# A change to a kernel

A Trainium2 kernel in raw Bass. Each change is traced through the code before it is run; then its result is given, and at the end why.

## The inputs

From the reference program:

~~~python
D_MODEL = 2048
BATCH = 1
SEQ = 256
DEPTH = 1
NSA_HEADS = 16
NSA_KV_GROUPS = 4
NSA_HEAD_DIM = 128
CMP_BLOCK = 32
CMP_STRIDE = 16
SEL_BLOCK = 64
SEL_TOPK = 16
WINDOW = 512
Q_BLOCK = 128
ROPE_THETA = 10000.0
FORCED_SCORE = 1.0e4
SSM_EXPAND = 2
SSM_D_INNER = SSM_EXPAND * D_MODEL
SSM_HEAD_DIM = 64
SSM_HEADS = SSM_D_INNER // SSM_HEAD_DIM
SSM_GROUPS = 8
SSM_STATE = 128
CONV_WIDTH = 4
SSD_CHUNK = 128
XBC_W = SSM_D_INNER + 2 * SSM_GROUPS * SSM_STATE
D_FF = 4 * D_MODEL
EPS = 1e-6
NEG_INF = -1e30
TINY = 1e-30
Q_W = NSA_HEADS * NSA_HEAD_DIM
KV_W = NSA_KV_GROUPS * NSA_HEAD_DIM
NSA_GATE_W = 3 * NSA_HEADS
IN_SIZES = (Q_W, KV_W, KV_W, KV_W, KV_W, KV_W, KV_W, NSA_GATE_W,
            SSM_D_INNER, XBC_W, SSM_HEADS, 2 * D_MODEL)
IN_W = sum(IN_SIZES)
kernel_name = "nsa_mamba2_gated_hybrid_block"
~~~

The reference program's inputs, by name, type and shape:

~~~text
x: float32 [1, 256, 2048]
positions: int32 [1, 256]
norm_mix_w: float32 [1, 2048]
w_in: float32 [1, 2048, 19568]
cmp_pos_k: float32 [1, 32, 128]
cmp_pos_v: float32 [1, 32, 128]
cmp_k_w1: float32 [1, 4096, 128]
cmp_k_w2: float32 [1, 128, 128]
cmp_v_w1: float32 [1, 4096, 128]
cmp_v_w2: float32 [1, 128, 128]
conv_w: float32 [1, 4, 6144]
conv_b: float32 [1, 6144]
dt_bias: float32 [1, 64]
a_log: float32 [1, 64]
ssm_d: float32 [1, 64]
ssm_norm_w: float32 [1, 4096]
w_proj_nsa: float32 [1, 2048, 2048]
w_proj_ssm: float32 [1, 4096, 2048]
w_out: float32 [1, 2048, 2048]
norm_mlp_w: float32 [1, 2048]
w_up: float32 [1, 2048, 8192]
w_down: float32 [1, 8192, 2048]
norm_final_w: float32 [2048]
~~~

## The kernel

This version passes the check below. Parts that the changes do not touch are left out, as marked.

~~~python
from contextlib import ExitStack
import numpy as np
import concourse.bass as bass
from concourse import mybir
F32 = mybir.dt.float32
F32R = mybir.dt.float32r
BF16 = mybir.dt.bfloat16
I32 = mybir.dt.int32
ALU = mybir.AluOpType
ACT = mybir.ActivationFunctionType
AX = mybir.AxisListType
ds = bass.ds
# ... lines 13 to 68 left out
def build(nc, a, out):
    ctx = ExitStack()
    with ctx:
        def sb(name, shape, dt=F32, c=ctx):
            return c.enter_context(nc.sbuf_tensor(name, shape, dt))
        def sem(name):
            return ctx.enter_context(nc.semaphore(name))
# ... lines 76 to 90 left out
        XR = sb("XR", [P, 2, NC])
# ... lines 92 to 105 left out
        RSX = sb("RSX", [P, 4])
# ... lines 107 to 138 left out
        s_rx = sem("norm_factor_of_x_ready")
        s_cva = sem("conv_tiles_copied")
        s_cvp = sem("conv_taps_added")
        s_ang = sem("angles_ready")
        s_sin = sem("sines_ready")
        s_dts = sem("dt_steps_dve")
        s_dta = sem("dt_steps_act")
        s_acs = sem("cumulative_sums")
        s_rope = sem("rotated")
        s_xp = sem("compression_blocks_ready")
        s_cmp = sem("compression_halves_multiplied")
        s_cpa = sem("first_compression_half_copied")
        s_cpd = sem("second_compression_half_copied")
        s_hid = sem("compression_products")
        s_hta = sem("compression_tanh")
        s_hs = sem("compression_hidden_ready")
        s_kcr = sem("compressed_key_rotated")
        s_vcd = sem("compressed_values_copied")
        s_stage = sem("attention_operands_staged")
        s_sc = sem("scores_ready")
        s_nm = sem("maxima_ready")
        s_ex = sem("exponentials_ready")
        s_rs = sem("branch_factors_ready")
        s_p = sem("probabilities_scaled")
        s_pb = sem("probability_blocks_turned")
        s_ps = sem("probability_blocks_spread")
        s_bb = sem("bc_blocks_turned")
        s_bsp = sem("bc_blocks_spread")
        s_gt = sem("gate_tanh_ready")
        s_cw = sem("conv_weights_staged")
        s_ct = sem("conv_tanh_done")
        s_xs = sem("conv_output_ready")
        s_pg = sem("scan_operands_staged")
        s_xb = sem("conv_blocks_turned")
        s_xsp = sem("conv_blocks_spread")
        s_xt = sem("token_rows_copied")
        s_xd = sem("scan_inputs_ready")
        s_xdd = sem("skip_term_ready")
        s_cb = sem("cb_products")
        s_cbc = sem("cb_copied")
        s_att = sem("cumulative_sums_transposed")
        s_atc = sem("cumulative_rows_copied")
        s_ato = sem("cumulative_rows_stored")
        s_row = sem("cumulative_rows_spread")
        s_na = sem("column_sums_staged")
        s_dx = sem("decay_ready")
        s_w = sem("scan_weights_ready")
        s_st = sem("state_product")
        s_stc = sem("state_copied")
        s_y0 = sem("first_chunk_product")
        s_y0d = sem("first_chunk_read")
        s_yc = sem("channel_products_ready")
        s_yt = sem("channel_products_copied")
# ... lines 192 to 197 stand in the diff
        s_e3d = sem("y_read_by_dve")
        s_hr = sem("residual_landed")
        s_tb = sem("blocks_turned")
        s_sp = [sem(f"turned_blocks_spread{n}") for n in range(2)]
        s_hw = sem("residual_weighted")
        s_l0 = sem("last_rows_multiplied")
        s_la = sem("last_rows_added")
        s_fr = sem("final_rsqrt_ready")
        s_fin = [[sem(f"output_ready{t}{n}") for n in range(2)] for t in range(2)]
        s_wf = sem("final_weights_landed")
        s_out = sem("output_stored")
        w_in = a["w_in"].rearrange("(k p) c -> p k c", p=P)
        def load_group(sp, C, j, w, k0, c0):
            sl = j % RING
            if not (isinstance(C, int) and 8 * C + j < RING):
                sp.wait_ge(s_lo, 8 * C + j - RING + 1)
            sp.dma_start(raw[:, sl, :, :], w[:, ds(k0 + 2 * j, 2), ds(c0, NC)]).then_inc(s_raw[sl], 16)
        def load_chunk(sp, C, w, k0, c0):
            for j in range(8):
                load_group(sp, C, j, w, k0, c0)
        def split_hi(act, C, j):
            sl = j % RING
            act.wait_ge(s_raw[sl], 16 * (2 * C + j // RING + 1))
            if not (isinstance(C, int) and 8 * C + j < RING):
                act.wait_ge(s_mm, 8 * C + j - RING + 1)
            act.activation(hi[:, sl, :, :], raw[:, sl, :, :], ACT.Copy).then_inc(s_hi, 1)
        def split_lo(dve, C, j):
            sl = j % RING
            dve.wait_ge(s_hi, 8 * C + j + 1)
            dve.tensor_tensor(lo[:, sl, :, :], raw[:, sl, :, :], hi[:, sl, :, :].bitcast(F32),
                              ALU.subtract).then_inc(s_lo, 1)
        def slots(eng, split, C, n, hooks, last=False):
            for s in range(n):
                g = s + LEAD
                if not (last and g >= n):
                    split(eng, C + g // 8, g % 8)
                for h in hooks.get(s, ()):
                    h()
        def mm_chunk(pe, C, par, Lh, Ll, hooks, s0=0, need=None, n=NC):
            if not (isinstance(C, int) and C < 2):
                pe.wait_ge(s_acc, C - 1)
            for j in range(8):
                for (se, v) in (need or {}).get(j, ()):
                    pe.wait_ge(se, v)
                mm_group(pe, 8 * C + j, par, j, Lh, Ll, n)
                for h in hooks.get(s0 + j, ()):
                    h()
        def mm_group(pe, g, par, j, Lh, Ll, n=NC):
            sl = g % RING if isinstance(g, int) else j % RING
            pe.wait_ge(s_lo, g + 1)
            for kk in range(2):
                k = 2 * j + kk
                for t in range(2):
                    o = acc[par][t][:, 0:n]
# ... lines 252 to 257 left out
        def mm_rows(pe, g, par, j, t, Lh, Ll):
            sl = g % RING
            pe.wait_ge(s_lo, g + 1)
            for kk in range(2):
                k = 2 * j + kk
                o, xh, xl = acc[par][t][:, :], Lh[:, k, t * P:(t + 1) * P], Ll[:, k, t * P:(t + 1) * P]
# ... lines 264 to 273 left out
        def pe_turn(pe, e, src, ready=(), banks=None, sm=None):
            if banks is None:
# ... lines 276 to 285 left out
        def act_split_t(act, e, Lh, k0, wc=None, banks=None, sm=None, done=None, halves=(0, 1)):
            for b in halves:
                act.wait_ge(sm or s_tr, 2 * e + b + 1)
                for c in range(2):
# ... lines 290 to 294 left out
                    x = act.activation(o, src, ACT.Copy, scale=wc[:, ct:ct + 1] if wc is not None else 1.0)
                x.then_inc(done or s_tra, 1)
        def dve_split_t(dve, e, Lh, Ll, k0, wc=None, banks=None, sa=None, done=None, halves=(0, 1)):
            for b in halves:
                dve.wait_ge(sa or s_tra, 2 * e + b + 1)
                for c in range(2):
# ... lines 301 to 307 left out
                    if wc is None:
# ... lines 309 to 322 left out
        def spread(n, ct=None):
            v = TSS[n % 2].rearrange("p (a m j) -> p m a j", a=4, j=32)
            return v if ct is None else v[:, 2 * ct:2 * ct + 2, :, :]
        def tokens(L, k0, n=4):
            return L[:, k0:k0 + n, :].rearrange("p c (t a j) -> p (c t) a j", t=2, a=4)
        def act_split_s(act, n, Lh, k0, wc=None, later=0):
            act.wait_ge(s_sp[n % 2], 64 * (n // 2 + 1) + later)
            if wc is None:
# ... lines 331 to 335 left out
        def dve_split_s(dve, n, e, Lh, Ll, k0, wc=None):
            dve.wait_ge(s_tra, 2 * e + 2)
            if wc is None:
# ... lines 339 to 409 left out
        flat_xr = XR[:, :, :].rearrange("p t n -> p (t n)")
# ... lines 411 to 417 left out
        ZT = sb("ZT", [P, 2, NC], c=post)
# ... lines 419 to 428 left out
        MG = (Y, XR)
        PT = XDT
        XS = XC.rearrange("p a s -> p (a s)")
        ZR = XR
# ... lines 433 to 503 left out
        def _(pool):
            def rms(n, width, o):
# ... lines 506 to 508 left out
                pool.tensor_scalar(VV[:, 0:2], VV[:, 0:2], EPS, None, ALU.add)
# ... lines 510 to 530 left out
            pool.tensor_tensor(FOLD[:, :], identf[:, 0:NG * NCMP], identf[:, 64:64 + NG * NCMP], ALU.add)
# ... lines 532 to 562 left out
                    pool.dma_start(w1v[n][:, :, :].rearrange("p t n -> p (t n)").rearrange("p (i h) -> p i h", i=CMP)[:, i0:i1, :],
                                   a[w].rearrange("(i d) h -> d i h", d=P)[:, i0:i1, :]).then_inc(s_w1[n], 16)
            pool.wait_ge(s_hid, 1)
            pool.dma_start(SMG, w_in[:, :, NG0:NG0 + 3 * NH]).then_inc(s_smw, 16)
            pool.dma_start(SMD, w_in[:, :, DT0:DT0 + SH]).then_inc(s_smw, 16)
            pool.wait_ge(s_atc, 1)
            pool.dma_start(acs_rows.rearrange("(h l) -> h l", h=SH), ACST).then_inc(s_ato, 16)
            def stage_conv(m, tile):
                pool.wait_ge(s_cvp, m + 1)
                taps = COLS[:, CCW:CCW + 192].rearrange("p (i t) -> p i t", i=4)
                pool.tensor_copy(CWs[:, 0:4, :], taps[:, :, ds(tile, 4)]).then_inc(s_cw, 1)
                pool.tensor_copy(CWs[:, 4, :], COLS[:, ds(tile + CCB, 4)]).then_inc(s_cw, 1)
            pool.wait_ge(s_kcr, 2)
            pool.wait_ge(s_vcd, 1)
            pool.wait_ge(s_acc, C_AT)
            def spread_probs(n):
                pool.wait_ge(s_pb, n + 1)
                if n:
                    pool.wait_ge(s_tr, 2 * (E_AT + EPV + PER_AT * ((n - 1) // 4) + (n - 1) % 4) + 2)
                for a in range(4):
                    pool.dma_start(PTS[n // 4][:, S * a:S * (a + 1)],
                                   PBT[n][32 * a:32 * (a + 1), :].rearrange("i (b n) -> i b n", b=4)).then_inc(s_ps, 16)
            def spread_bc(i):
                pool.wait_ge(s_bb, i + 1)
                for a in range(4):
                    pool.dma_start(flat_xr[:, S * a:S * (a + 1)],
                                   flat_y[32 * a:32 * (a + 1), :].rearrange("i (b n) -> i b n", b=4)).then_inc(s_bsp, 16)
            for i in range(NG):
                if i:
                    pool.wait_ge(s_tr, 2 * (E_AT + EPV + PER_AT * (i - 1) + 3) + 2)
                else:
                    pool.wait_ge(s_tr, 2 * E_AT)
                    pool.wait_ge(s_tra, 2 * E_AT)
                    pool.wait_ge(s_trd, E_AT)
                for kt in range(2):
                    for b in range(2):
                        pool.tensor_copy(VSs[:, kt, b, :], V_(kt, b)[:, HD * i:HD * (i + 1)]).then_inc(s_stage, 1)
                pool.tensor_copy(VCs[0:NCMP, :], VCB[:, i, :]).then_inc(s_stage, 1)
                stage_conv(i, 32 + 4 * i)
                if i < 3:
                    spread_bc(i)
                for r in range(4):
                    spread_probs(4 * i + r)
            def stage_scan(g):
                pool.wait_ge(s_e3d, g + 1)
                pool.tensor_copy(NWs[:, :], COLS[:, ds(4 * g + CSN, 4)]).then_inc(s_pg, 1)
            def load_rows(g):
                if not (isinstance(g, int) and g == 0):
                    pool.wait_ge(s_ey, g)
                pool.tensor_copy(NAs[:, :, :], ACS[:, :, ds(8 * g, 8)]).then_inc(s_na, 1)
                pool.dma_start(W[:, :, :, :].rearrange("p h c l -> p (h c l)"),
                               acs_rows[ds(8 * S * g, 8 * S)].partition_broadcast(P)).then_inc(s_row, 16)
            def spread_rows(t):
# ... lines 616 to 621 stand in the diff
                    pool.tensor_tensor(heads8(XD[:, t, :]), heads8(XTOK[:, t, :]),
                                       DBC[:, 8 * g:8 * g + 8].unsqueeze(2).broadcast_to([P, 8, SH]),
                                       ALU.mult).then_inc(s_xdd, 1)
            pool.wait_ge(s_trd, E_X0)
            pool.wait_ge(s_tra, 2 * E_X0)
# ... lines 627 to 632 stand in the diff
                rms(2 + 2 * t, NC, RS[:, 0:2])
                spread_rows(t)
# ... lines 635 to 640 stand in the diff
            for t in range(2):
                pool.dma_start(H[:, t, :], x_rows[:, t, :]).then_inc(s_hr, 16)
            for n in range(4):
                spread_blocks(pool, n, E_PB2 + max(n - 1, 0))
            pool.dma_start(GA[:, 0, :], a["norm_final_w"].partition_broadcast(P)).then_inc(s_wf, 16)
            for n in range(4):
                spread_blocks(pool, 4 + n, E_WO + n - 1)
            pool.wait_ge(s_v, 1)
            pool.tensor_tensor(RS[:, 2:4], VV[:, 0:2], mhalf[:, 0:2], ALU.pow).then_inc(s_pow, 1)
            for n in range(16):
                spread_blocks(pool, 8 + n, E_MLP + n - 1)
            for t in range(2):
                pool.wait_ge(s_v, t + 2)
                pool.tensor_tensor(RS[:, t:t + 1], VV[:, t:t + 1], mhalf[:, 0:1], ALU.pow).then_inc(s_fr, 1)
        @block.tensor
        def _(pe):
            pe.wait_ge(s_const, 1)
            pe.wait_ge(s_nw, 16)
            pe.transpose(X6[:, 0:16], NAT[0:16, 4, :], identf[0:16, 0:16]).then_inc(s_colp, 1)
            def turn_x(n):
                free = [(s_tra, 2 * n - 2), (s_trd, n - 1)] if n > 1 else []
                pe_turn(pe, E_U + n, GA[:, :, NC * n:NC * (n + 1)], [(s_x[n], 16)] + free, banks=UB[n % 2], sm=s_tr)
            def small(q):
                pe.wait_ge(s_sml, 2)
                o = X7[0:SMALL, 0:S]
                for k in range(4 * q, 4 * q + 4):
                    wh, wl = LBh[:, k, 0:SMALL], LBl[:, k, 0:SMALL]
                    pe.matmul(o, wh, LAh[:, k, :], start=(k == 0), stop=False)
                    pe.matmul(o, wh, LAl[:, k, :], start=False, stop=False)
                    x = pe.matmul(o, wl, LAh[:, k, :], start=False, stop=(k == KT - 1))
                if q == 3:
                    x.then_inc(s_smm, 1)
            def turn_columns():
                pe.wait_ge(s_small, 16 * N_SMALL)
                pe.wait_ge(s_colc, 1)
                for n, (r, c) in enumerate(((96, 16), (96, 112), (96, 208), (64, 304))):
                    x = pe.transpose(X6[:, c:c + r], NAT[0:r, n, :], identf[0:r, 0:r])
                x.then_inc(s_colp, 1)
            def turn_small():
                pe.wait_ge(s_smt, 1)
                pe.wait_ge(s_vcd, 1)
                for t in range(2):
                    x = pe.transpose(X6[:, SMALL * t:SMALL * (t + 1)], SMT[:, t * P:(t + 1) * P],
                                     identf[0:SMALL, 0:SMALL])
                x.then_inc(s_smt, 1)
            def cumsum():
                pe.wait_ge(s_dts, 2)
                da = DA[:, :, :].rearrange("p t h -> p (t h)")
                pe.wait_ge(s_colc, 2)
                pe.matmul(X6[:, 0:P], tri[:, :], da, start=True, stop=True)
                pe.matmul(X6[:, P:2 * P], ones[:, :], da, start=True, stop=True).then_inc(s_acs, 1)
            def compress(n):
# ... lines 693 to 729 left out
            mm_chunk(pe, C_VC, 1, LAh, LAl, {0: [turn_columns], 2: [lambda: pe_turn(pe, E_KC, XR, [(s_acc, C_KC + 1)])],
                                             6: [lambda: compress(0)], 7: [lambda: compress_fold(0)]})
            mm_chunk(pe, C_KS, 0, LAh, LAl, {1: [compress_k2],
                                             2: [lambda: pe_turn(pe, E_VC, XR, [(s_acc, C_VC + 1)])],
# ... lines 734 to 779 left out
            for i in range(0, NG):
# ... lines 781 to 783 left out
                if i == 3:
                    late.setdefault(SL_BC[i] % 32, []).append(lambda C=C, e=e: pe_turn(pe, e + EBC, XR, [(s_acc, C + 2)]))
# ... lines 786 to 856 left out
            def scan_iteration(C, par, e, g=None):
                hooks = scan_hooks(g) if g is not None else {}
                hooks[8] = hooks.get(8, []) + [lambda: pe_turn(pe, e, XR, [(s_acc, C + 1)])]
                for k in range(2):
                    mm_chunk(pe, C + k, (par + k) % 2, LAh, LAl, {s - 8 * k: v for s, v in hooks.items() if s // 8 == k})
# ... lines 862 to 871 left out
            for s, (c, j) in enumerate(PAIR):
# ... lines 873 to 877 left out
                for h in hooks.get(s, ()):
# ... lines 879 to 883 left out
            def mm_last(C, par):
                pe.wait_ge(s_acc, C - 1)
                for j in range(4):
                    mm_group(pe, 8 * C + j, par, j, LAh, LAl)
                for j in range(4, 8):
                    x = mm_rows(pe, 8 * C + j, par, j, 0, LAh, LAl)
                x.then_inc(s_l0, 1)
                for j in range(4, 8):
                    x = mm_rows(pe, 8 * C + j, par, j, 1, LAh, LAl)
# ... lines 893 to 903 left out
        def _(act):
            def take(C, par, o, n=NC, func=ACT.Copy, scale=RSX[:, 0:1]):
                act.wait_ge(s_mm, 8 * C + 8)
                act.activation(o, acc[par][0][:, 0:n], func, scale=scale).then_inc(s_xa, 1)
# ... lines 908 to 968 left out
            def take_kc():
                act.wait_ge(s_rx, 1)
                take(C_KC, 0, XR[:, 0, :])
            slots(act, split_hi, C_KC, 8, {2: [lambda: split_x(3)], 3: [lambda: squares_of_x(0)], 4: [lambda: squares_of_x(1)],
                                           7: [take_kc]})
            slots(act, split_hi, C_VC, 8, {2: [lambda: copy_t(E_KC, KV[:, 0:2, :])], 5: [sines], 6: [lambda: first_half(0)], 7: [lambda: take(C_VC, 1, XR[:, 0, :]), lambda: hidden(0, 1)]})
            slots(act, split_hi, C_KS, 8, {2: [lambda: copy_t(E_VC, KV[:, 0:2, :])], 6: [lambda: first_half(1)], 7: [lambda: take(C_KS, 0, XR[:, 0, :]), lambda: hidden(1, 4)]})
            slots(act, split_hi, C_VS, 8, {0: [small_hi], 2: [lambda: copy_t(E_KS, key_cols(0, 0))],
                                           7: [lambda: take(C_VS, 1, V_(0, 0)), copy_small]})
            slots(act, split_hi, C_KW, 8, {1: [gates_dt], 2: [softplus], 7: [lambda: take(C_KW, 0, XR[:, 0, :])]})
            slots(act, split_hi, C_VW, 8, {0: [decay_ends, copy_cumsums], 2: [lambda: copy_t(E_KW, key_cols(1, 0))],
                                           7: [lambda: take(C_VW, 1, V_(0, 1))]})
# ... lines 981 to 1024 left out
            def gate_first(C, par, G, c0):
                take(C, par, G[:, 0, ds(c0, NC)], func=ACT.Tanh, scale=RSX[:, 2:3])
# ... lines 1027 to 1032 left out
            for i in range(NG):
                C, e = C_AT + 4 * i, E_AT + PER_AT * i
                hk, late = late, {}
                for s, f in ((7, lambda C=C: take(C, C_AT % 2, XR[:, 0, :])),
                             (SL_Q, lambda e=e: copy_t(e + EQ, QT(0, 2).rearrange("p (a s) -> p a s", a=2))),
                             (15, lambda C=C: take(C + 1, (C_AT + 1) % 2, XR[:, 0, :])),
# ... lines 1039 to 1042 left out
                             (31, lambda C=C, i=i: gate_first(C + 3, (C_AT + 1) % 2, GB, NC * i)),
                             (31, lambda C=C, i=i: gate_second(C + 3, GB, NC * i))):
                    h = hk if s < 32 else late
                    h[s % 32] = h.get(s % 32, []) + [f]
                for r in range(4):
                    n, s0 = 4 * i + r, SL_S[i][r]
                    for s, f in ((s0 + A_EXP, lambda n=n: exps(n)), (s0 + A_MUL, lambda n=n: scale_probs(n)),
                                 (s0 + A_PV, lambda n=n, e=e, r=r, i=i: head_out(n, e + EPV + r))):
                        h = hk if s < 32 else late
                        h[s % 32] = h.get(s % 32, []) + [f]
                slots(act, split_hi, C, 32, hk)
            for i in range(2):
                slots(act, split_hi, C_PA + 2 * i, 16, {} if i else late)
            def take_z(C, par, t):
                take(C, par, ZR[:, 0, :])
                act.wait_ge(s_acc, C + 1)
                act.activation(ZT[:, :, :], ZR[:, :, :], ACT.Tanh, scale=0.5).then_inc(s_zt, 1)
            def token_rows(g):
                act.wait_ge(s_xsp, 64 * g + 64)
                v = XS.rearrange("p (a t c i) -> p t c a i", a=4, t=2, c=4)
                for t in range(2):
                    x = act.activation(XTOK[:, t, :].rearrange("p (c a i) -> p c a i", c=4, a=4), v[:, t, :, :, :], ACT.Copy)
                x.then_inc(s_xt, 1)
            def scan_exp(g, c):
                act.wait_ge(s_na, g + 1)
                act.wait_ge(s_row, 16 * g + 16)
                for h in range(8):
                    act.activation(W[:, h, c, :], W[:, h, c, :], ACT.Relu, bias=NAs[:, c, h:h + 1], scale=-1.0)
                act.drain()
                act.activation(W[:, :, c, :], W[:, :, c, :], ACT.Exp, scale=-1.0).then_inc(s_dx, 1)
            def scan_state(g):
                act.wait_ge(s_st, g + 1)
                act.activation(ST[:, :], X7[:, :], ACT.Copy).then_inc(s_stc, 1)
            def scan_squares(g):
                act.wait_ge(s_yg, g + 1)
                for t in range(2):
                    act.activation(ZT[:, t, :], Y[:, t, :], ACT.Square, accum_out=SS[:, t:t + 1]).then_inc(s_ss, 1)
            def scan_norm(g):
                act.wait_ge(s_pow, g + 3)
                for t in range(2):
                    x = act.activation(Y[:, t, :], Y[:, t, :], ACT.Copy, scale=RS[:, t:t + 1])
                act.drain().then_inc(s_yn, 1)
            def scan_split(g, k0):
                act.wait_ge(s_pg, g + 1)
                act_split_t(act, g, LBh, k0, NWs, banks=(X6, X7), sm=s_e3, done=s_e3a)
            def scan_hooks(g, k0):
                hooks = {1: [lambda: token_rows(g), lambda: scan_exp(g, 0)], 2: [lambda: scan_exp(g, 1)], 4: [lambda: scan_state(g)]}
                if g == 7:
                    hooks.update({7: [lambda: scan_squares(g)], 8: [lambda: scan_norm(g)], 10: [lambda: scan_split(g, k0)]})
                else:
                    hooks.update({5: [lambda: copy_channels(2 * g + 1)], 7: [lambda: copy_channels(2 * g + 2)], 9: [lambda: scan_squares(g)],
                                  10: [lambda: scan_norm(g)], 12: [lambda: scan_split(g, k0)]})
                return hooks
# ... lines 1096 to 1104 stand in the diff
                slots(act, split_hi, C, 16, hk)
            scan_iteration(C_X0, C_X0 % 2, E_X0, 4)
            for i in range(4):
                scan_iteration(C_L1 + 2 * i, C_L1 % 2, E_L1 + i, 5 + i, i, 4 * i)
            with act.Fori(0, 2) as i:
                slots(act, split_hi, C_PB1 + 2 * i, 16, {})
            for i in range(3):
                scan_iteration(C_L2 + 2 * i, C_L2 % 2, E_L2 + i, 9 + i, i + 4, 4 * i)
            hk = scan_hooks(7, 12)
            slots(act, split_hi, C_PB2, 16, hk)
            slots(act, split_hi, C_PB2 + 2, 8, {3: [lambda: act_split_s(act, 0, LAh, 0)], 6: [lambda: act_split_s(act, 1, LAh, 4)]})
            slots(act, split_hi, C_PB2 + 3, 8, {5: [lambda: act_split_s(act, 2, LAh, 8)]})
            def residual_squares(C, n):
                act.wait_ge(s_acc, C + 1)
                for t in range(2):
                    act.activation(XC[:, 2 * t:2 * t + 2, :].rearrange("p a s -> p (a s)"), H[:, t, NC * n:NC * (n + 1)],
                                   ACT.Square, accum_out=SS2[:, t, n:n + 1]).then_inc(s_ss, 1)
            for n in range(4):
                w = COLS[:, CN2 + 4 * n - 4:CN2 + 4 * n]
                slots(act, split_hi, C_WO + n, 8,
                      {4 + (n > 0): [lambda: act_split_s(act, n + 3, LBh, 4 * n - 4, w) if n else act_split_s(act, 3, LAh, 12)], 7: [lambda: residual_squares(C_WO + n, n)]})
            def first_rows(C, par):
                act.wait_ge(s_pow, 11)
                take(C, par, XR[:, 0, :], func=ACT.Relu, scale=RS[:, 2:3])
            def mlp(i, last=False, first=False):
                C, e = C_MLP + 8 * i, E_MLP + 4 * i
                hk = {}
                for k in range(4):
                    hk[8 * k + 7] = [lambda k=k: first_rows(C + k, (C_MLP + k) % 2)]
                    hk[8 * k + 11] = [lambda k=k: act_split_s(act, 8 + k, LAh, 4 * k, later=128 * i)]
                    if last and k < 3:
                        hk[8 * k + 39] = [lambda k=k: residual_squares(C + 4 + k, k)]
                if first:
                    hk[4] = [lambda: act_split_s(act, 7, LBh, 12, COLS[:, CN2 + 12:CN2 + 16])]
                slots(act, split_hi, C, 64, hk, last)
            mlp(0, first=True)
            with act.Fori(1, 3) as i:
                mlp(i)
            mlp(3, last=True)
            for t in range(2):
                act.wait_ge(s_la, t + 1)
                act.activation(XC[:, 2 * t:2 * t + 2, :].rearrange("p a s -> p (a s)"), H[:, t, 3 * NC:4 * NC],
                               ACT.Square, accum_out=SS2[:, t, 3:4]).then_inc(s_ss, 1)
                act.wait_ge(s_hw, t + 4)
                act.wait_ge(s_fr, t + 1)
                act.activation(GB[:, t, PART[t][1]], GB[:, t, PART[t][1]], ACT.Copy, scale=RS[:, t:t + 1]).then_inc(s_fin[t][1], 1)
            act.wait_ge(s_fin[1][1], 1)
            act.dma_start(out_rows[:, 1, PART[1][1]], GB[:, 1, PART[1][1]]).then_inc(s_out, 16)
        @block.vector
        def _(dve):
            def take(C, par, o, xa, n=NC):
                dve.wait_ge(s_xa, xa)
                dve.tensor_scalar(o, acc[par][1][:, 0:n], RSX[:, 1:2], None, ALU.mult).then_inc(s_acc, 1)
# ... lines 1158 to 1161 left out
            def rope():
# ... lines 1163 to 1166 left out
                dve.tensor_tensor(hv(Y[:, :, :]), hv(XR[:, :, :]), cos, ALU.mult)
                for o, i_ in ((0, 64), (64, 0)):
                    sin = TAB[:, 0, 0:2, o:o + 64].unsqueeze(2).broadcast_to([P, 2, 4, 64])
                    dve.tensor_tensor(hv(T2)[:, :, :, o:o + 64], hv(XR[:, :, :])[:, :, :, i_:i_ + 64], sin, ALU.mult)
                dve.drain()
                dve.tensor_tensor(Y[:, :, :], Y[:, :, :], T2, ALU.add).then_inc(s_rope, 1)
# ... lines 1173 to 1203 left out
            def reduce_angles(f):
                steps = [(KK, ANG, 1.0 / two_pi, 0.25 * f), (KK, KK, 1.0, 12582912.0), (KK, KK, 1.0, -12582912.0)]
                for o, i_, m, ad in steps:
                    dve.drain()
                    dve.tensor_scalar(o[:, :, :], i_[:, :, :], m, ad, ALU.mult, ALU.add)
                r = RR[:, f, :, :]
                for prev, c in ((ANG[:, :, :], c1), (r, c2), (r, c3)):
                    dve.drain()
                    dve.scalar_tensor_tensor(r, KK[:, :, :], -c, prev, ALU.mult, ALU.add)
                dve.drain()
                dve.tensor_scalar(r, r, 0.5 * np.pi * f, None, ALU.add)
# ... lines 1215 to 1218 left out
            def gates_dt():
# ... lines 1220 to 1223 left out
                dve.tensor_tensor(TM[:, 0, :, :], raw_dt, ROWS[:, 0, :].unsqueeze(1).broadcast_to([P, 2, SH]), ALU.add)
# ... lines 1225 to 1228 left out
            def softplus():
                dve.wait_ge(s_dta, 1)
                g = SM[:, :, 0:3 * NH].rearrange("p t (h b) -> p t h b", b=3)
                for o, i_ in ((GR[:, :, 0:2], g[:, 1, :, 1:3]), (GR[:, :, 2:4], g[:, 0, :, 1:3]),
                              (GR[:, :, 4:5], g[:, 0, :, 0:1]), (GR[:, :, 5:6], g[:, 1, :, 0:1])):
                    dve.tensor_scalar(o, i_, 0.5, 0.5, ALU.mult, ALU.add)
                dve.wait_ge(s_dta, 4)
                x0, d, e, ln, m = (TM[:, k, :, :] for k in range(5))
                dve.tensor_scalar(d, e, 1.0, None, ALU.add)
                dve.drain()
                dve.tensor_scalar(d, d, -1.0, None, ALU.add)
# ... lines 1240 to 1242 left out
                dve.tensor_tensor(d, d, m, ALU.add)
                dve.tensor_tensor(ln, ln, m, ALU.add)
# ... lines 1245 to 1251 left out
                dve.scalar_tensor_tensor(DT[:, :, :], x0, 0.0, ln, ALU.max, ALU.add)
# ... lines 1253 to 1260 left out
            def blocks(n, e, c):
# ... lines 1262 to 1265 left out
                for h in range(2):
                    x = dve.tensor_tensor(XP[:, STR * h:STR * (h + 1), :, :].rearrange("p i g j -> p g j i"), q[:, :, h:h + NCMP, :],
                                          COLS[:, c + STR * h:c + STR * (h + 1)].unsqueeze(1).unsqueeze(1).broadcast_to([P, NG, NCMP, STR]),
                                          ALU.add)
# ... lines 1270 to 1273 left out
            def hidden(n):
                dve.wait_ge(s_hta, n + 1)
                dve.scalar_tensor_tensor(HS[:, :], HT[:, :], 1.0, X7[:, 0:NG * NCMP], ALU.add, ALU.mult).then_inc(s_hs, 1)
            def key_rope():
# ... lines 1278 to 1286 left out
                dve.tensor_tensor(KCN[:, 0, :], KCN[:, 0, :], KCN[:, 1, :], ALU.add).then_inc(s_kcr, 1)
# ... lines 1288 to 1293 left out
            def take_rope(C, par, xa):
                take(C, par, XR[:, 1, :], xa)
# ... lines 1296 to 1301 left out
            def take_kc():
                dve.wait_ge(s_rx, 1)
                take(C_KC, 0, XR[:, 1, :], C_KC + 1)
            slots(dve, split_lo, C_KC, 8, {2: [lambda: split_x(3)], 7: [take_kc]})
            slots(dve, split_lo, C_VC, 8, {1: [columns, angles, lambda: reduce_angles(0)], 2: [lambda: blocks(0, E_KC, CPK)],
                                           3: [lambda: reduce_angles(1)], 6: [lambda: second_half(0)], 7: [lambda: take(C_VC, 1, XR[:, 1, :], C_VC + 1), lambda: hidden(0)]})
# ... lines 1308 to 1310 left out
            slots(dve, split_lo, C_VS, 8, {1: [small_lo], 2: [value_copy, lambda: copy_t(E_KS, key_cols(0, 2))],
                                           7: [lambda: take(C_VS, 1, V_(1, 0), C_VS + 1)]})
            slots(dve, split_lo, C_KW, 8, {1: [gates_dt], 3: [softplus], 6: [cumsums], 7: [lambda: take_rope(C_KW, 0, C_KW + 1)]})
            slots(dve, split_lo, C_VW, 8, {2: [lambda: copy_t(E_KW, key_cols(1, 2))],
                                           7: [lambda: take(C_VW, 1, V_(1, 1), C_VW + 1)]})
            def maxima(n):
# ... lines 1317 to 1319 left out
                dve.tensor_tensor(SCB[:, :, :], X7[:, S:S + 2 * NCMP].rearrange("p (t j) -> p t j", t=2), CNEG[:, :, :], ALU.add)
# ... lines 1321 to 1325 left out
                dve.scalar_tensor_tensor(SCB[:, :, :], SCB[:, :, :], SCALE, NM[:, 4:6].unsqueeze(2).broadcast_to([P, 2, NCMP]),
                                         ALU.mult, ALU.add).then_inc(s_nm, 1)
            def factors(n):
# ... lines 1329 to 1331 left out
                dve.tensor_reduce(SUM[:, 4:6], EC[:, :, :], AX.X, ALU.add)
# ... lines 1333 to 1353 left out
            def turn_bc():
                dve.drain()
                for t in range(2):
                    x = dve.transpose(flat_y.rearrange("p (b c t j) -> p t c b j", b=4, c=4, t=2)[:, t, :, :, :],
                                      XR[:, t, :].rearrange("p (c i b) -> p c b i", c=4, b=4))
# ... lines 1359 to 1363 left out
            def taps(m, k):
                dve.wait_ge(s_cva, 2 * m + 2)
                for ct in range(4):
                    dve.scalar_tensor_tensor(XC[:, ct, k:S], TH[:, ct, 0:S - k], CWs[:, 3 - k, ct:ct + 1],
                                             XC[:, ct, k:S], ALU.mult, ALU.add)
# ... lines 1369 to 1371 left out
            def conv_out(m, o):
                dve.wait_ge(s_ct, m + 1)
                dve.scalar_tensor_tensor(o, TH[:, :, :], 1.0, XC[:, :, :], ALU.add, ALU.mult).then_inc(s_xs, 1)
            def gate_out(G, c0, n):
                dve.wait_ge(s_gt, n + 1)
                dve.tensor_scalar(G[:, :, ds(c0, NC)], G[:, :, ds(c0, NC)], 0.5, 0.5, ALU.mult, ALU.add)
            dve.drain().then_inc(s_xs, 1)
            dve.drain().then_inc(s_cvp, 1)
            dve.drain().then_inc(s_e3d, 1)
            late = {}
            for i in range(NG):
                C, e = C_AT + 4 * i, E_AT + PER_AT * i
                hk, late = late, {}
                for s, f in ((7, lambda C=C: take_rope(C, C_AT % 2, C + 1)),
                             (SL_Q, lambda e=e: copy_t(e + EQ, QT(2, 4).rearrange("p (a s) -> p a s", a=2))),
                             (15, lambda C=C: take(C + 1, (C_AT + 1) % 2, XR[:, 1, :], C + 2)),
                             (SL_BC[i] + 1, lambda i=i: taps(i, 1)), (SL_BC[i] + 2, lambda i=i: taps(i, 2)),
                             (SL_BC[i] + 3, lambda i=i: taps(i, 3)),
                             (15, lambda i=i: turn_bc() if i < 3 else None),
                             (SL_BC[i] + 5, lambda i=i: dve.wait_ge(s_ps, 64 * 9) if i == 2 else None),
                             (SL_BC[i] + 5, lambda i=i: conv_out(i, BCT[:, 4 * i:4 * i + 4, :])),
                             (23, lambda C=C, i=i: take(C + 2, C_AT % 2, GA[:, 1, NC * i:NC * (i + 1)], C + 3)),
                             (27, lambda i=i: gate_out(GA, NC * i, 2 * i)),
                             (31, lambda C=C, i=i: take(C + 3, (C_AT + 1) % 2, GB[:, 1, NC * i:NC * (i + 1)], C + 4)),
                             (31, lambda i=i: gate_out(GB, NC * i, 2 * i + 1))):
                    h = hk if s < 32 else late
                    h[s % 32] = h.get(s % 32, []) + [f]
                for r in range(4):
                    n, s0 = 4 * i + r, SL_S[i][r]
                    for s, f in ((s0 + A_MAX, lambda n=n: maxima(n)), (s0 + A_SUM, lambda n=n: factors(n)),
                                 (s0 + A_TURN, lambda n=n: turn_probs(n)),
                                 (s0 + A_PV, lambda n=n, e=e, r=r, i=i: head_out(n, e + EPV + r))):
                        h = hk if s < 32 else late
                        h[s % 32] = h.get(s % 32, []) + [f]
                slots(dve, split_lo, C, 32, hk)
            def mult_gate(C, par, cols):
                dve.wait_ge(s_mm, 8 * C + 8)
                for t in range(2):
                    x = dve.tensor_tensor(GA[:, t, cols], acc[par][t][:, :], GA[:, t, cols], ALU.mult)
                x.then_inc(s_acc, 1)
            for i in range(2):
                C = C_PA + 2 * i
                hk = {} if i else late
                hk[7] = hk.get(7, []) + [lambda: mult_gate(C, C_PA % 2, ds(2 * NC * i, NC))]
                hk[15] = [lambda: mult_gate(C + 1, (C_PA + 1) % 2, ds(2 * NC * i + NC, NC))]
                slots(dve, split_lo, C, 16, hk)
            def scan_w(g, c):
                dve.wait_ge(s_dx, 2 * g + c + 1)
                for hb in range(2):
                    v = W[:, 4 * hb:4 * hb + 4, c, :]
                    x = dve.tensor_tensor(v, v, CBB[:, c, :].unsqueeze(1).broadcast_to([P, 4, P]), ALU.mult)
                x.then_inc(s_w, 1)
            def scan_split(g, k0):
                dve.wait_ge(s_pg, g + 1)
                dve_split_t(dve, g, LBh, LBl, k0, NWs, banks=(X6, X7), sa=s_e3a, done=s_e3d)
            def scan_first(g):
                dve.wait_ge(s_cb, g + 1)
# ... lines 1429 to 1440 stand in the diff
                YO = XDT[:, 0, :]
                dve.tensor_tensor(heads8(YO), heads8(X6[:, :]),
                                  EA1[:, ds(8 * g, 8)].unsqueeze(2).broadcast_to([P, 8, SH]), ALU.mult)
                dve.tensor_tensor(Y[:, 1, :], X7[:, :], XD[:, 1, :], ALU.add)
                dve.drain()
                dve.tensor_tensor(Y[:, 1, :], Y[:, 1, :], YO, ALU.add)
                dve.drain()
                dve.scalar_tensor_tensor(Y[:, :, :], Y[:, :, :], 0.5, ZT[:, :, :], ALU.mult, ALU.mult).then_inc(s_yg, 1)
            def scan_hooks(g, k0):
                a, b, c = (5, 6, 10) if g == 7 else (6, 8, 13)
                return {0: [lambda: scan_first(g)], 1: [lambda: scan_inputs(g)],
                        2: [lambda: scan_w(g, 0)], 3: [lambda: scan_w(g, 1)], a: [lambda: scan_y0(g)], b: [lambda: scan_y1(g)],
                        c: [lambda: scan_split(g, k0)]}
            def scan_inputs(g):
                dve.wait_ge(s_xt, g + 1)
                for c in range(2):
                    dve.tensor_tensor(heads8(XDT[:, c, :]), heads8(XTOK[:, c, :]),
                                      DT[:, c, 8 * g:8 * g + 8].unsqueeze(2).broadcast_to([P, 8, SH]), ALU.mult)
                dve.drain()
                dve.tensor_tensor(heads8(XDS[:, :]), heads8(XDT[:, 0, :]),
                                  DST[:, 8 * g:8 * g + 8].unsqueeze(2).broadcast_to([P, 8, SH]), ALU.mult).then_inc(s_xd, 1)
            def turn_rows(m):
                dve.drain()
                for h in range(2):
# ... lines 1465 to 1473 stand in the diff
                hk[12] = [lambda: conv_out(m, XC[:, :, :])] + hk.get(12, [])
                hk[13] = [lambda: turn_rows(m)] + hk.get(13, [])
                hk[15] = [lambda: take(C + 1, (par + 1) % 2, ZR[:, 1, :], xa + 2)]
                slots(dve, split_lo, C, 16, hk)
            def add_gated(groups, par, cols, o, T):
                dve.wait_ge(s_mm, groups)
                for t in range(2):
                    x = dve.tensor_tensor(T[:, t, :], acc[par][t][:, :], GB[:, t, cols], ALU.mult)
                x.then_inc(s_acc, 1)
                dve.drain()
                return dve.tensor_tensor(GA[:, :, cols] if o is None else o[:, :, :], GA[:, :, cols], T[:, 0:2, :], ALU.add)
            scan_iteration(C_X0, C_X0 % 2, 4, XA_X0)
            for i in range(4):
                scan_iteration(C_L1 + 2 * i, C_L1 % 2, 5 + i, XA_X0 + 2 + 2 * i, i, 4 * i)
            with dve.Fori(0, 2) as i:
                C = C_PB1 + 2 * i
                slots(dve, split_lo, C, 16, {7: [lambda: add_gated(8 * C + 8, C_PB1 % 2, ds(2 * NC * i, NC), None, PT)],
                                             15: [lambda: add_gated(8 * C + 16, (C_PB1 + 1) % 2, ds(2 * NC * i + NC, NC), None, PT)]})
            for i in range(3):
                scan_iteration(C_L2 + 2 * i, C_L2 % 2, 9 + i, XA_X0 + 10 + 2 * i, i + 4, 4 * i)
            def merge(n, groups):
                add_gated(groups, (C_PB2 + n) % 2, slice(NC * n, NC * n + NC), MG[n % 2], MG[n % 2])
            def turn_merged(n):
                dve.drain()
                turn_blocks(dve, n, MG[n % 2])
            hk = scan_hooks(7, 12)
            hk[13] = [lambda: merge(0, 8 * C_PB2 + 14)]
            hk[14] = [lambda: turn_merged(0)]
            hk[15] = [lambda: merge(1, 8 * C_PB2 + 16)]
            slots(dve, split_lo, C_PB2, 16, hk)
            slots(dve, split_lo, C_PB2 + 2, 8, {0: [lambda: turn_merged(1)], 3: [lambda: dve_split_s(dve, 0, E_PB2, LAh, LAl, 0)],
                                                6: [lambda: dve_split_s(dve, 1, E_PB2 + 1, LAh, LAl, 4)],
                                                7: [lambda: merge(2, 8 * C_PB2 + 24), lambda: turn_merged(2)]})
            slots(dve, split_lo, C_PB2 + 3, 8, {5: [lambda: dve_split_s(dve, 2, E_PB2 + 2, LAh, LAl, 8)],
                                                7: [lambda: merge(3, 8 * C_PB2 + 32), lambda: turn_merged(3)]})
            def add_residual(C, par, n):
                dve.wait_ge(s_mm, 8 * C + 8)
                for t in range(2):
                    x = dve.tensor_tensor(H[:, t, NC * n:NC * (n + 1)], acc[par][t][:, :], H[:, t, NC * n:NC * (n + 1)], ALU.add)
                x.then_inc(s_acc, 1)
            def turn_residual(n):
                dve.drain()
                turn_blocks(dve, n, H[:, :, NC * n:NC * (n + 1)])
            dve.wait_ge(s_hr, 32)
            for n in range(4):
                w = COLS[:, CN2 + 4 * n - 4:CN2 + 4 * n]
                slots(dve, split_lo, C_WO + n, 8,
                      {4 + (n > 0): [lambda: dve_split_s(dve, n + 3, E_WO + n - 1, LBh, LBl, 4 * n - 4, w) if n else
                           dve_split_s(dve, 3, E_PB2 + 3, LAh, LAl, 12)],
                       7: [lambda: add_residual(C_WO + n, (C_WO + n) % 2, n), lambda: turn_residual(n)]})
            def row_variance(n):
                dve.wait_ge(s_ss, n)
                dve.tensor_reduce(SS[:, 0:2], SS2[:, :, :], AX.X, ALU.add)
                dve.drain()
                dve.tensor_scalar(VV[:, 0:2], SS[:, 0:2], 1.0 / D, EPS, ALU.mult, ALU.add).then_inc(s_v, 1)
            row_variance(SS_WO)
            def mlp_rows(n, C, par, xa):
                dve.wait_ge(s_xa, xa)
                dve.wait_ge(s_pow, 11)
                dve.tensor_scalar(XR[:, 1, :], acc[par][1][:, :], RS[:, 3:4], 0.0, ALU.mult, ALU.max).then_inc(s_acc, 1)
                dve.drain()
                dve.tensor_tensor(Y[:, :, :], XR[:, :, :], XR[:, :, :], ALU.mult)
# ... lines 1536 to 1561 left out
            def last_variance(t):
                dve.wait_ge(s_ss, SS_WO + 7 + t)
                dve.tensor_reduce(SS[:, t:t + 1], SS2[:, t, :], AX.X, ALU.add)
                dve.drain()
                dve.tensor_scalar(VV[:, t:t + 1], SS[:, t:t + 1], 1.0 / D, EPS, ALU.mult, ALU.add).then_inc(s_v, 1)
            for t, done, v in ((0, s_l0, 1), (1, s_mm, 8 * C_END)):
                dve.wait_ge(done, v)
                dve.tensor_tensor(H[:, t, c3], acc[(C_END - 1) % 2][t][:, :], H[:, t, c3], ALU.add).then_inc(s_la, 1)
# ... lines 1570 to 1596 left out
~~~

## The check

Each version is built for the chip and then run in the instruction-level simulator with its race detector on. The run must end, and the outputs must be finite and agree with the reference within bounds. A version can fail by a data race, a semaphore race, a deadlock, NaN or inf, wrong values, a read of memory that it has not written, or a refusal by the build. The simulator fills memory that was never written with NaN and refuses most reads of bytes that still belong to an earlier tile.

## Change 1, to the kernel above

~~~diff
--- before.py
+++ after.py
@@ -192,6 +192,7 @@
         s_ey = sem("second_chunk_products")
         s_zt = sem("z_tanh_ready")
         s_yg = sem("gated_y_ready")
+        s_zg = sem("z_gated")
         s_yn = sem("normed_y_ready")
         s_e3 = sem("y_transposed")
         s_e3a = sem("y_read_by_act")
@@ -616,6 +617,10 @@
                 pool.wait_ge(s_xb, t + 1)
                 for a in range(4):
                     pool.dma_start(XS[:, S * a:S * (a + 1)], TB[32 * a:32 * (a + 1), :].rearrange("i (b n) -> i b n", b=4)).then_inc(s_xsp, 16)
+            def gate_z(g):
+                pool.wait_ge(s_zt, g + 1)
+                pool.scalar_tensor_tensor(ZT[:, :, :], ZT[:, :, :], 1.0, ZR[:, :, :], ALU.add, ALU.mult)
+                pool.drain().then_inc(s_zg, 1)
             def skip_term(g):
                 pool.wait_ge(s_xd, g + 1)
                 for t in range(2):
@@ -627,6 +632,7 @@
             pool.wait_ge(s_ato, 16)
             def scan_iteration(t, m):
                 if t:
+                    gate_z(t - 1)
                     skip_term(t - 1)
                 stage_conv(m, 4 * t)
                 load_rows(t)
@@ -635,6 +641,7 @@
                 stage_scan(t)
             for t in range(8):
                 scan_iteration(t, 4 + t)
+            gate_z(7)
             skip_term(7)
             rms(18, NC, RS[:, 0:2])
             pool.wait_ge(s_ey, 8)
@@ -1096,9 +1103,13 @@
             def copy_channels(n):
                 act.wait_ge(s_yc, n)
                 act.activation(YT[:, :], X7[:, :], ACT.Copy).then_inc(s_yt, 1)
+            def take_x(C, par, g):
+                if g is not None:
+                    act.wait_ge(s_zg, g + 1)
+                take(C, par, XR[:, 0, :])
             def scan_iteration(C, par, e, m, g=None, k0=None):
                 hk = scan_hooks(g, k0) if g is not None else {}
-                hk[7] = [lambda: take(C, par, XR[:, 0, :])] + hk.get(7, [])
+                hk[7] = [lambda: take_x(C, par, g)] + hk.get(7, [])
                 hk[8] = [lambda: conv(e, m)]
                 hk[12] = hk.get(12, []) + [lambda: conv_tanh(m)]
                 hk[15] = [lambda: take_z(C + 1, (par + 1) % 2, m)]
@@ -1429,12 +1440,10 @@
                 dve.tensor_tensor(CBB[:, 0:2, :], X7[:, 0:2 * P].rearrange("p (c l) -> p c l", c=2),
                                   tri[:, :].unsqueeze(1).broadcast_to([P, 2, P]), ALU.mult)
                 dve.tensor_copy(CBB[:, 2, :], X7[:, 2 * P:3 * P]).then_inc(s_cbc, 1)
-                dve.wait_ge(s_zt, g + 1)
-                dve.scalar_tensor_tensor(ZT[:, :, :], ZT[:, :, :], 1.0, ZR[:, :, :], ALU.add, ALU.mult)
-                dve.drain()
             def scan_y0(g):
                 dve.wait_ge(s_y0, g + 1)
                 dve.wait_ge(s_xdd, 2 * g + 2)
+                dve.wait_ge(s_zg, g + 1)
                 dve.tensor_tensor(Y[:, 0, :], X7[:, :], XD[:, 0, :], ALU.add).then_inc(s_y0d, 1)
             def scan_y1(g):
                 dve.wait_ge(s_ey, g + 1)
@@ -1465,9 +1474,13 @@
                     x = dve.transpose(TB[:, :].rearrange("p (b t c i) -> p c t b i", b=4, t=2, c=4)[:, 2 * h:2 * h + 2, :, :, :],
                                       XC[:, 2 * h:2 * h + 2, :].rearrange("p c (t j b) -> p c t b j", t=2, b=4))
                 x.then_inc(s_xb, 1)
+            def take_x(C, par, xa, g):
+                if g is not None:
+                    dve.wait_ge(s_zg, g + 1)
+                take(C, par, XR[:, 1, :], xa)
             def scan_iteration(C, par, m, xa, g=None, k0=None):
                 hk = scan_hooks(g, k0) if g is not None else {}
-                hk[7] = [lambda: take(C, par, XR[:, 1, :], xa + 1)] + hk.get(7, [])
+                hk[7] = [lambda: take_x(C, par, xa + 1, g)] + hk.get(7, [])
                 hk[9] = [lambda: taps(m, 1)] + hk.get(9, [])
                 hk[10] = hk.get(10, []) + [lambda: taps(m, 2)]
                 hk[11] = hk.get(11, []) + [lambda: taps(m, 3)]
~~~

### Trace

**Step 1. Hunks in order.**
- Semaphore list: adds `s_zg`.
- GpSimd helper `gate_z(g)`: waits `s_zt >= g+1`, computes `ZT = (ZT + 1) * ZR` with `scalar_tensor_tensor`, then `pool.drain().then_inc(s_zg, 1)`. It touches `ZT` and `ZR`, both SBUF `[P, 2, NC]`; `ZR = XR`.
- GpSimd `scan_iteration(t, m)`: for t > 0 `gate_z(t - 1)` precedes `skip_term(t - 1)`. After the loop, `gate_z(7)` precedes `skip_term(7)`.
- ScalarE: `take_x` waits `s_zg >= g+1` before writing `XR[:, 0, :]` at slot 7.
- VectorE `scan_first`: loses its `s_zt` wait, the gating instruction and a drain. `scan_y0` gains a wait on `s_zg`.
- VectorE: `take_x` waits `s_zg` before writing `XR[:, 1, :]` at slot 7.

**Step 2. Is the new instruction legal on GpSimd?** Both inputs and the output are SBUF fp32 tiles of one shape, with an immediate 1.0. No PSUM operand is involved, so the Trainium skill's ban on GpSimd touching PSUM (PSUM page) is respected. `ZT` and `ZR` start on the same partition. Printed GpSimd code already uses `tensor_tensor`, `tensor_scalar` and `tensor_copy`; no printed line uses `scalar_tensor_tensor` there. The Trainium skill does not say whether that opcode exists on this engine. This stays as a residual build risk, without evidence of a refusal.

**Step 3. Counts of `s_zt` and `s_zg`.** ScalarE increments `s_zt` in `take_z`, slot 15 of each `scan_iteration`. There are 1 (`C_X0`) + 4 + 3 = 8 of these. GpSimd runs `gate_z` for g = 0..6 inside t = 1..7 and g = 7 after the loop, which is 8 increments of `s_zg`, all from one in-order queue. ScalarE and VectorE `take_x` have g = None first, then 0..3 and 4..6, asking for 1..7. `scan_y0` asks for 1..8. Each threshold can be met only by its own `gate_z`; none is ambiguous.

**Step 4. Does GpSimd see complete operands?** In `take_z`, ScalarE writes `ZR[:, 0, :]` and increments `s_xa`. VectorE's take waits on that, writes `ZR[:, 1, :]` and increments `s_acc`. ScalarE then runs `act.wait_ge(s_acc, C + 1)`, writes all of `ZT` with Tanh, and increments `s_zt`. The wait in `gate_z` therefore covers both halves of `ZR` and the whole of `ZT`, and also ScalarE's read of `ZR`. First trip: `s_zt = 1` after iteration 0, then `gate_z(0)` runs at the head of GpSimd iteration 1. Nothing is read early.

**Step 5. Can `XR` be overwritten while GpSimd reads it?** This is the danger of moving the reader. In iteration t = 1 (g = 0), the next writers are the two slot 7 takes. Both now execute `wait_ge(s_zg, g + 1)`, that is 1, before the write. The increment sits on a drain; the PSUM page of the Trainium skill says a drain waits for the engine to go fully idle, so the read is finished. A middle trip, g = 3, waits 4 and is the same. The `C_PB1` loop after it writes `XDT` (as `PT`) and `GA`, not `XR`. For g = 7 there is no `take_x`; the next writer of `XR` is `merge(1, ...)` at slot 15 on VectorE, whose queue passed `dve.wait_ge(s_zg, 8)` in `scan_y0(7)` at slot 5. Both halves are protected on the last trip too.

**Step 6. Readers and overwriters of `ZT`.** `scan_y1` reads `ZT` in its last instruction. It runs at slot 8 (slot 6 for g = 7), after `scan_y0` at slot 6 (slot 5), where the `s_zg` wait now stands. ScalarE's `scan_squares` overwrites `ZT`, but waits `s_yg >= g+1`, which follows the VectorE read and hence `gate_z(g)`. The next `take_z` writes `ZT` at slot 15, later on the same ScalarE queue. The write by GpSimd is enclosed on both sides.

**Step 7. What else did the removed drain order?** The removed `dve.drain()` stood after the writes of `CBB`, and `scan_w` reads `CBB` on the same engine. The VectorE page of the Trainium skill warns that a same-engine read after write is not safe by itself. The hooks are 0: `scan_first`, 1: `scan_inputs`, 2 and 3: `scan_w`. `scan_inputs` contains its own `dve.drain()` between its `XDT` writes and the `XDS` instruction, so an explicit drain still falls between the `CBB` writes and their first VectorE read. It holds for g = 7 as well, because slots 0 to 3 do not change. The increment `s_cbc` preceded the removed drain, so its ordering for other engines is unaltered.

**Step 8. What else did the removed `s_zt` wait order?** It told VectorE that ScalarE had finished slot 15 of the previous iteration. VectorE's following writes are `XDT`/`XDS` in `scan_inputs`, behind `s_xt`, which ScalarE raises in slot 1 of the current iteration, later in its FIFO. The lo splits wait on `s_hi`. `ZR` and `ZT` are covered by steps 5 and 6. No access is left relying on the old wait.

**Step 9. Is there a cycle?** For t = 1, ScalarE and VectorE may stop at slot 7 until `s_zg >= 1`. GpSimd must first finish iteration 0, ending with `stage_scan(0)` (`s_e3d >= 1`, met by VectorE's initial drain increment), and `spread_rows(0)`, which needs `s_xb >= 1` from slot 13 of iteration 0. Then `gate_z(0)` needs only slot 15 of iteration 0. For t = 2, GpSimd iteration 1 runs `load_rows(1)` (`s_ey >= 1`), `rms(4, ...)`, `spread_rows(1)` and `stage_scan(1)`, all fed by slots of iteration 1; those lie past slot 7, but `gate_z(0)` heads GpSimd iteration 1 and has already released slot 7. `skip_term(0)` comes after `gate_z(0)`, and needs `s_xd` from slot 1, which has no dependence on `s_zg`. At the end, `gate_z(7)` needs `s_zt = 8` from the last iteration's slot 15, before `C_PB2` starts; `scan_y0(7)` then proceeds. Every wait points backwards.

**Step 10. Values and neighbours.** The formula is the former one, `(ZT + 1) * ZR`, and `scan_y1` still multiplies by 0.5. On GpSimd, the preceding `stage_scan` writes `NWs` and the following `skip_term` writes `XD`; neither overlaps `ZT` or `XR`. Each Q7 core works on its own partitions, and no cross-partition read occurs. The left-out body of `rms` and the left-out aliases among lines 411 to 433 are not seen.

**Step 11. Weighing.** No race, cycle or missing producer was found. The riskiest new access is GpSimd's read of `ZR` against the next x tile in `XR`, closed by `act.wait_ge(s_zg, g + 1)` and `dve.wait_ge(s_zg, g + 1)` in the two `take_x` helpers. The remaining doubt is whether the builder takes `scalar_tensor_tensor` on GpSimd. The forecast is that the version passes.

Verdict before the run: it passes the check (chance of passing: 82 in 100).

### Result

The version was refused by the build.

~~~text
ValueError: I-1958: Engine Pool is invalid for TensorScalarPtr instruction. Must be DVE. A scalar_tensor_tensor runs only on the Vector engine (DVE), and the compiler refuses the program. Use nc.vector.scalar_tensor_tensor
  line 504, in build: @block.gpsimd
  line 643, in _: scan_iteration(t, 4 + t)
  line 635, in scan_iteration: gate_z(t - 1)
  line 622, in gate_z: pool.scalar_tensor_tensor(ZT[:, :, :], ZT[:, :, :], 1.0, ZR[:, :, :], ALU.add, ALU.mult)
~~~

## Trying a fix

The message refuses an instruction at build time: `scalar_tensor_tensor` lowers to TensorScalarPtr, which only the Vector engine may run, and the call was issued on Pool. Its line 622 is the middle line of `gate_z`, reached from line 635 at the first nonzero t of the loop at 643. Change 1 moved that instruction from `scan_first` on VectorE into `gate_z` and kept the fused form; step 2 left this open as a doubt. A repair must keep the gating on GpSimd and form `(ZT + 1) * ZR` from kinds that printed GpSimd lines already issue: `tensor_scalar` with an immediate, then `tensor_tensor`. The product reads what the addition wrote, so a completed write must separate them. Every other printed `scalar_tensor_tensor` is on VectorE, so no second place needs mending.

~~~diff
--- before.py
+++ after.py
@@ -620,5 +620,7 @@
             def gate_z(g):
                 pool.wait_ge(s_zt, g + 1)
-                pool.scalar_tensor_tensor(ZT[:, :, :], ZT[:, :, :], 1.0, ZR[:, :, :], ALU.add, ALU.mult)
+                pool.tensor_scalar(ZT[:, :, :], ZT[:, :, :], 1.0, None, ALU.add)
+                pool.drain()
+                pool.tensor_tensor(ZT[:, :, :], ZT[:, :, :], ZR[:, :, :], ALU.mult)
                 pool.drain().then_inc(s_zg, 1)
             def skip_term(g):
~~~

Both replacement kinds already stand on GpSimd in printed lines, so this refusal should go. The new `pool.drain()` orders the sum before the product, and the old drain still carries `s_zg` after both. The fp32 value is the same sum and product, and no semaphore count changes. The remaining risk is a fault hidden by the early refusal, in the moved waits or a left-out alias of `ZT`; steps 4 to 9 leave it small. Chance of passing: 88 in 100.

The patched version failed with a data race.

~~~text
RaceCondition: Single-core race (core 0)
WRITE(XDT) without proper synchronization with prior op READ(XDT) which is DVE instruction #936, but this WRITE is only synchronized with DVE instructions through #935.
Prior Instruction I-17522 : DVE TensorTensor out=[dt.float32@GA_set:R[DVE_tmp_17523][[4096, 128], [2048, 2], [1, 512]]] in=[dt.float32@GA_set:R[DVE_tmp_17523][[4096, 128], [2048, 2], [1, 512]], dt.float32@XDT_set:[[1024, 128], [1, 1024]]] op=AluOpType.add 
Current Instruction I-17535 : DVE TensorTensor wait:S[token_rows_copied]>=5 out=[dt.float32@XDT_set:[[1024, 128], [1, 512]]] in=[dt.float32@XTOK_set:[[1024, 128], [1, 512]], dt.float32@DT_set+32:[[128, 128], [1, 8], [0, 64]]] op=AluOpType.mult 
~~~

### A second try, on top of the first

The run shows the build refusal gone and another fault of change 1 that it hid. `PT = XDT`, and in the `C_PB1` loop `add_gated` ends at slot 15 with an addition into `GA` that reads `XDT`; this is I-17522, DVE instruction #936. The next `scan_iteration` has g = 4: `scan_first(4)`, then `scan_inputs(4)`, whose wait for 5 marks its write of `XDT`, I-17535. Change 1 deleted `dve.drain()` at the end of `scan_first`, so nothing fences the read from the write; the wait on `s_xt` comes from ScalarE, and the drain inside `scan_inputs` follows the write. Step 7 followed only `CBB`, step 8 only the `s_zt` wait. A repair must supply a VectorE fence before that write. Restoring the drain in `scan_first` does so for every g and leaves the gating on GpSimd.

~~~diff
--- before.py
+++ after.py
@@ -1443,4 +1443,5 @@
                                   tri[:, :].unsqueeze(1).broadcast_to([P, 2, P]), ALU.mult)
                 dve.tensor_copy(CBB[:, 2, :], X7[:, 2 * P:3 * P]).then_inc(s_cbc, 1)
+                dve.drain()
             def scan_y0(g):
                 dve.wait_ge(s_y0, g + 1)
~~~

The drain stands after `add_gated` and before `scan_inputs` on the same queue, so the read of `XDT` is complete when the write starts. It waits on no semaphore and changes no count, so it adds no cycle. The run had passed g = 0 to 3, so the moved waits held there. What remains unproved is g = 4 to 7 and the merge after them, where `s_zg` at 8 orders the reuse of `XR`. Chance of passing: 91 in 100.

The patched version passed the check.

The run confirms the patched version in the simulator, not on a chip. The patch cures both faults and keeps the gating on GpSimd. It gives up the removal of VectorE's drain and splits one instruction into two with a drain between. The restored drain is needed for `XDT` at g = 4; it stands at every g, as before the change. No run tested `pool.drain()` between the two instructions alone.

## Why change 1 failed

The rule that decides the refusal comes from the message: a `scalar_tensor_tensor` runs only on the Vector engine. Before the change the call stood in `scan_first` on that engine.

The second rule is that a VectorE instruction which overwrites what an earlier VectorE instruction reads needs that read to be finished. The drain at the end of `scan_first` had supplied this for `XDT`.

On a chip. The build refuses this version, so no program exists and nothing reaches a chip.

The trace in hindsight. Step 2 went wrong first. It checked memory, dtype and shape, noted that "no printed line uses `scalar_tensor_tensor` there", and left the opcode as "a residual build risk, without evidence of a refusal"; step 11 repeated the doubt and still forecast a pass. The printed code gave a hint: every other printed `scalar_tensor_tensor` is issued by `dve`. A hint is not the rule, which the message states.

The second fault could be decided from printed lines. Step 5 noted that the `C_PB1` loop writes `XDT` (as `PT`), but only to clear `XR`. Step 7 asked what else the removed drain ordered and looked at `CBB` alone. Step 8 placed the writes of `XDT` behind `s_xt`, which ScalarE raises and which says nothing of VectorE's own read in `add_gated`; its conclusion, "No access is left relying on the old wait", is true of the wait, but it leaves out the drain that went with it. Step 11's "No race, cycle or missing producer was found" rested on that gap.

The counts of step 3 hold: eight `gate_z` calls and eight `s_zt` increments. The waits on `s_zg` stayed as the change wrote them in the patched version, which passed.

To carry over. When a change moves an instruction to another engine, check that the opcode itself exists there before tracing its waits: a `scalar_tensor_tensor` must stay on the Vector engine. When it also removes a drain, list every buffer that the drain ordered, under each alias and across the loops in between, and include reads that a later write overtakes.
